# A change to a kernel

A Trainium2 kernel in raw Bass. Each change is traced through the code before it is run; then its result is given, and at the end why.

## The inputs

From the reference program:

~~~python
D_MODEL = 1024
BATCH = 1
SEQ = 512
DEPTH = 1
DEC_BATCH = 1
DEC_SEQ = 64
PAST_LEN = 1024
CHUNK = 64
N_META = 16
POOL_W = D_MODEL // 2
POOL_WINDOWS = (2, 4, 8, 16)
N_POOL_GROUPS = len(POOL_WINDOWS)
POOL_GC = POOL_W // N_POOL_GROUPS
POOL_STATE = max(POOL_WINDOWS) - 1
SB_HEADS = 8
SB_HEAD_DIM = 64
ATTN_W = SB_HEADS * SB_HEAD_DIM
QBLOCK = 128
D_FF = 4 * D_MODEL
IN_W = POOL_W + 3 * ATTN_W + 2 * D_MODEL
LN_EPS = 1e-5
ALPHA = (2.0 * DEPTH) ** 0.25
BETA_INIT = (8.0 * DEPTH) ** -0.25
SB_SCALE = SB_HEAD_DIM ** -0.5
kernel_name = "hybrid_pool_stickbreak_streaming_step"
_drawn_inputs = setup_inputs
def setup_inputs(seed: int = 0) -> dict:
    key = jax.random.key(seed)
    ks = jax.random.split(key, 24)
    def nrm(k, shape, scale):
        return jax.random.normal(k, shape, jnp.float32) * scale
    return {
        "x_prompt": nrm(ks[0], (BATCH, SEQ, D_MODEL), 1.0),
        "x_sample": nrm(ks[1], (DEC_BATCH, DEC_SEQ, D_MODEL), 1.0),
        "cache_k": nrm(ks[2], (DEPTH, DEC_BATCH, PAST_LEN, SB_HEADS, SB_HEAD_DIM), 1.0),
        "cache_v": nrm(ks[3], (DEPTH, DEC_BATCH, PAST_LEN, SB_HEADS, SB_HEAD_DIM), 1.0),
        "state_pool": nrm(ks[4], (DEPTH, DEC_BATCH, POOL_STATE, POOL_W), 1.0),
        "meta": nrm(ks[5], (N_META, D_MODEL), 1.0),
        "ln_in_g": 1.0 + nrm(ks[6], (D_MODEL,), 0.05),
        "ln_in_b": nrm(ks[7], (D_MODEL,), 0.02),
        "w_in": nrm(ks[8], (DEPTH, D_MODEL, IN_W), D_MODEL ** -0.5),
        "b_in": nrm(ks[9], (DEPTH, IN_W), 0.02),
        "w_pool_grp": nrm(ks[10], (DEPTH, N_POOL_GROUPS, POOL_GC, POOL_GC), POOL_GC ** -0.5),
        "pool_scale": 1.0 + nrm(ks[11], (DEPTH, POOL_W), 0.1),
        "w_br_pool": nrm(ks[12], (DEPTH, POOL_W, D_MODEL), POOL_W ** -0.5 * BETA_INIT),
        "w_br_attn": nrm(ks[13], (DEPTH, ATTN_W, D_MODEL), ATTN_W ** -0.5 * BETA_INIT),
        "w_out": nrm(ks[14], (DEPTH, D_MODEL, D_MODEL), D_MODEL ** -0.5 * BETA_INIT),
        "b_out": nrm(ks[15], (DEPTH, D_MODEL), 0.02),
        "ln1_g": 1.0 + nrm(ks[16], (DEPTH, D_MODEL), 0.05),
        "ln1_b": nrm(ks[17], (DEPTH, D_MODEL), 0.02),
        "w_mlp1": nrm(ks[18], (DEPTH, D_MODEL, D_FF), D_MODEL ** -0.5 * BETA_INIT),
        "b_mlp1": nrm(ks[19], (DEPTH, D_FF), 0.02),
        "w_mlp2": nrm(ks[20], (DEPTH, D_FF, D_MODEL), D_FF ** -0.5 * BETA_INIT),
        "b_mlp2": nrm(ks[21], (DEPTH, D_MODEL), 0.02),
        "ln2_g": 1.0 + nrm(ks[22], (DEPTH, D_MODEL), 0.05),
        "ln2_b": nrm(ks[23], (DEPTH, D_MODEL), 0.02),
    }
def setup_inputs(seed=0):
    import zlib
    import numpy as np
    out = dict(_drawn_inputs(seed))
    spreads = {}
    factors = {'cache_k': 8.0,
     'cache_v': 3.957,
     'state_pool': 4.142,
     'ln_in_b': 2.737,
     'pool_scale': 3.919,
     'b_out': 3.435,
     'ln1_b': 2.84,
     'b_mlp1': 6.828,
     'b_mlp2': 3.356,
     'ln2_b': 2.912}
    for name, (base, spread) in spreads.items():
        noise = np.random.default_rng([zlib.crc32(name.encode()), seed]).standard_normal(out[name].shape)
        drawn = base * np.exp(spread * noise) if base else spread * noise
        out[name] = __import__('jax').numpy.asarray(drawn.astype(out[name].dtype))
    for name, factor in factors.items():
        out[name] = (out[name] * factor).astype(out[name].dtype)
    return out
~~~

## The kernel

This version passes the check below. Parts that the changes do not touch are left out, as marked.

~~~python
from contextlib import ExitStack
import concourse.bass as bass
from concourse import mybir
F32 = mybir.dt.float32
F32R = mybir.dt.float32r
BF16 = mybir.dt.bfloat16
ALU = mybir.AluOpType
ACT = mybir.ActivationFunctionType
P = 128
D_MODEL, META, SEQ, DEC, PAST = 1024, 16, 512, 64, 1024
HEADS, HD = 8, 64
ATTN_W, POOL_W, D_FF = HEADS * HD, 512, 4096
POOL_WINDOWS = (2, 4, 8, 16)
STATE = max(POOL_WINDOWS) - 1
T = META + SEQ + DEC
TA = SEQ + DEC
HT, HA = T // 2, TA // 2
KC = D_MODEL // P
PAIRS = HEADS // 2
# ... lines 20 to 51 left out
F_AT = [{f: n for n, f in enumerate(f_order(s))} for s in range(2)]
# ... lines 53 to 58 left out
QS = [max(0, P * b - META) for b in range(5)]
QW = [SEQ - q for q in QS]
SLOTS = 4
TAIL = T - P
SAMPLE_BLOCKS = [(8, 7, 6), (5, 4, 3), (2, 1, 0)]
ITEMS = 3 + HEADS
ZS = 3 * BANK
LATE_AT, LATE_W = {2: 0, 3: QW[2], 4: QW[2] + QW[3]}, QW[2] + QW[3] + QW[4]
EARLY_AT, EARLY_W = {0: 0, 1: BANK}, BANK + QW[1]
SP_LATE = 2 * EARLY_W
# ... lines 69 to 93 left out
LAG = 4
UP = META + SEQ
UT = UP + STATE + DEC
def bank_pieces(dst, n):
    at = 0
    while at < n:
        w = min(n - at, BANK - (dst + at) % BANK)
        yield dst + at, at, w
        at += w
def encoder_step(nc, x, wstream, w2_d, vecs_d, bv_d, kc_d, vc_d, state_d, wpool_d, y_out, k_out, v_out, s_out):
    with ExitStack() as ctx:
        base = 16512
        def sb(name, shape, dt, at):
            return nc.alloc_sbuf_tensor_at(name, [P] + shape, dt, offset=base + 4 * at)
# ... lines 108 to 112 left out
        h_hi = sb("h_hi", [KC, T], F32R, 8192)
        h_lo = sb("h_lo", [KC, T], F32R, 12928)
# ... lines 115 to 122 left out
        mask_new = sb("mask_new", [HEADS, DEC], BF16, 18824)
# ... lines 124 to 128 left out
        kcache = sb("kcache", [PAIRS, PAST], F32, A0)
        vcache = sb("vcache", [8, ATTN_W], F32, A0 + 4096)
        gates = sb("gates", [2, KC, TA], F32, A0)
        k_t = sb("k_t", [PAIRS, T], F32, A0 + 9216)
        q_t = sb("q_t", [PAIRS, SEQ], F32, A0 + 11584)
        q_s = sb("q_s", [HEADS, DEC], F32, A0 + 13632)
# ... lines 135 to 163 left out
        stay_hi = [sb(f"stay_hi{i}", [2, UNIT], F32R, A0 + at) for i, at in enumerate((4608, 9216, 18432))]
        stay_lo = [sb(f"stay_lo{i}", [2, UNIT], F32R, A0 + at + 2 * UNIT) for i, at in enumerate((4608, 9216, 18432))]
        r1 = sb("r1", [KC, TA], F32, A0)
        sum1, sumsq1, var1, rstd1, mean1 = (
            sb(name, [TA], F32, A0 + 27968 + i * TA)
            for i, name in enumerate(("sum1", "sumsq1", "var1", "rstd1", "mean1")))
# ... lines 170 to 175 left out
        sum2, sumsq2, var2, rstd2, mean2 = (
            sb(name, [TA], F32, A0 + 23040 + i * TA)
            for i, name in enumerate(("sum2", "sumsq2", "var2", "rstd2", "mean2")))
# ... lines 179 to 184 left out
        r0 = sb("r0", [KC, T], F32, A0 + 18752)
        rstd0, guess0 = (sb(name, [T], F32, A0 + 23488 + i * T) for i, name in enumerate(("rstd0", "guess0")))
        mean0 = sb("mean0", [HT], F32, A0 + 23488 + 2 * T)
        pair0 = sb("pair0", [KC // 2, HT], F32, A0 + 23488 + 3 * T)
        sq0 = sb("sq0", [KC, T], F32, A0 + 23488 + 5 * T)
# ... lines 190 to 243 left out
        class Norm:
# ... lines 245 to 266 left out
            def cols(self, h):
                return slice(h * self.hw, (h + 1) * self.hw)
# ... lines 269 to 275 left out
        def vec(col):
            return vecs[:, bass.ds(col, 1)]
# ... lines 278 to 282 left out
        def half0(h):
            return slice(h * HT, (h + 1) * HT)
# ... lines 285 to 326 left out
        def half(h):
            return slice(h * HA, (h + 1) * HA)
# ... lines 329 to 353 left out
        def both_sp(t, late, a, b):
            at, w = (SP_LATE, LATE_W) if late else (0, EARLY_W)
            return t[:, at:at + 2 * w].rearrange("p (e n) -> p e n", e=2)[:, :, a:b]
# ... lines 357 to 364 left out
        def _(sp):
# ... lines 366 to 381 left out
            sp.dma_start(kcache[:, :, :], kc_d).then_inc(kc_in, 16)
# ... lines 383 to 424 left out
        def _(pe):
            def split_ready(q4, j):
                pe.wait_ge(lo_split, 4 * q4 + j + 1)
            def product(out, j, k, hi, lo, first, last):
                w_h, w_l = whi[:, j % SPLIT, bass.ts(k, P)], wlo[:, j % SPLIT, bass.ts(k, P)]
# ... lines 430 to 432 left out
            def linear(q4, j, n, hi, lo, col, hw, chunk0=0, chunk_ready=None, part=(True, True)):
# ... lines 434 to 438 left out
                def mm(h, k):
                    c = slice(col + h * hw, col + (h + 1) * hw)
# ... lines 441 to 443 left out
                    free(h)
                    for k in range(KC):
                        if chunk_ready is not None:
                            chunk_ready(k, h)
                        last = mm(h, k)
                    if h == 0 and closes:
                        last.then_inc(half_done, 1)
                last.then_inc(unit_done, 1)
            def linear_pair(u, n, hi, lo, col, hw, chunk_ready=None, between=None):
                def mm(e, h, k):
                    c = slice(col + h * hw, col + (h + 1) * hw)
                    return product(lin[:, e, 0:hw], u + e, k, hi[:, k, c], lo[:, k, c], k == 0, k == KC - 1)
                for h in range(2):
                    if chunk_ready is None:
                        steps = [(e, k) for e in range(2) for k in range(KC)]
                    else:
                        steps = [(0, k) for k in range(LAG)]
                        for k in range(LAG, KC):
                            steps += [(0, k), (1, k - LAG)]
                        steps += [(1, k) for k in range(KC - LAG, KC)]
                    for e, k in steps:
                        if k == 0:
                            if h == 0:
                                split_ready((u + e) // 4, (u + e) % 4)
                            if n + h:
                                pe.wait_ge(bank_free[e], n + h)
                        if chunk_ready is not None and e == 0:
                            chunk_ready(k, h)
                        last = mm(e, h, k)
                        if k == KC - 1:
                            last.then_inc(unit_done if h else half_done, 1)
                        if (h, e, k) == (1, 0, 2) and between is not None:
                            between()
            def norm_shift(ln, h):
                pe.matmul(ln.shift_bank(h), inv_d[:, :], ln.r[:, 0, ln.cols(h)], start=True, stop=True)\
                    .then_inc(ln.s["shift_mm"], 1)
            def norm_sums(ln, h):
                c = ln.cols(h)
                if ln.direct:
                    pe.wait_ge(ln.s["sum"], ln.direct - 1)
                    pe.matmul(ln.mean_bank(h), inv_d[:, :], ln.sum[:, 0, c], start=True, stop=False)
                    pe.wait_ge(ln.s["sumsq"], ln.direct - 1)
                    pe.matmul(ln.sq_bank(h), inv_d[:, :], ln.sumsq[:, 0, c], start=True, stop=False)
                for i, k in enumerate(range(ln.direct, KC)):
                    pe.wait_ge(*ln.d_ready(h, i))
                    pe.matmul(ln.mean_bank(h), inv_d[:, :], ln.r[:, k, c], start=(k == 0), stop=(k == KC - 1))
                    pe.wait_ge(*ln.count("half_sq", h, i + 1))
                    pe.matmul(ln.sq_bank(h), inv_d[:, :], ln.sq[:, k % 2, c], start=(k == 0), stop=(k == KC - 1))\
                        .then_inc(ln.s["terms"], 1)
            def warm():
                pe.matmul(lin[:, 1, 0:P], inv_d[:, :], inv_d[:, :], start=True, stop=True)
            def square_sum(h, slot, first, last):
                op = pe.matmul(r0_sq(h), inv_d[:, :], sq0[:, slot, half0(h)], start=first, stop=last)
                if last:
                    op.then_inc(n0_terms, 1)
            pe.wait_ge(made, 1)
            for _ in range(WARM):
                warm()
            for p in range(KC // 2):
                pe.wait_ge(pair_added, p + 1)
                op = pe.matmul(r0_mean(0), inv_d[:, :], pair0[:, p, :], start=p == 0, stop=p == KC // 2 - 1)
            op.then_inc(n0_summed, 1)
            def half1_sum(k):
                pe.wait_ge(x_in[1][k // 2], 16)
                return pe.matmul(r0_mean(1), inv_d[:, :], r0[:, k, half0(1)], start=k == 0, stop=k == KC - 1)
            for k in range(EARLY0):
                half1_sum(k)
            for n, k in enumerate(SQ_ACT0):
                pe.wait_ge(n0_sq, n + 1)
                square_sum(0, k, n == 0, False)
            pe.wait_ge(n0_sq_v, 3)
            square_sum(0, SQ_DVE0[0], False, True)
            for k in range(EARLY0, KC):
                op = half1_sum(k)
            op.then_inc(n0_summed, 1)
            def keys_half(m, h, k):
                w_h, w_l = key_home(m)
                out, c = lin[:, m % 2, 0:HT], half0(h)
                pe.wait_ge(n0_hi, KC * h + k + 1)
                pe.matmul(out, w_h[:, bass.ts(k, P)], h_hi[:, k, c], start=k == 0, stop=False)
                pe.matmul(out, w_l[:, bass.ts(k, P)], h_hi[:, k, c], start=False, stop=False)
                pe.wait_ge(n0_lo, KC * h + k + 1)
                return pe.matmul(out, w_h[:, bass.ts(k, P)], h_lo[:, k, c], start=False, stop=k == KC - 1)
            def keys_pair(m0, h, between=None):
                done = unit_done if h else half_done
                for k in range(KC + LAG):
                    if k < KC:
                        if k == 0:
                            pe.wait_ge(lo_split, m0 + 1)
                            if 2 * h + m0 // 2:
                                pe.wait_ge(bank_free[0], N_K + 2 * h + m0 // 2)
                        last = keys_half(m0, h, k)
                        if k == KC - 1:
                            last.then_inc(done, 1)
                    if k >= LAG:
                        if k == LAG:
                            pe.wait_ge(lo_split, m0 + 2)
                            if 2 * h + m0 // 2:
                                pe.wait_ge(bank_free[1], N_K + 2 * h + m0 // 2)
                        last = keys_half(m0 + 1, h, k - LAG)
                        if k == KC + LAG - 1:
                            last.then_inc(done, 1)
                    if between is not None and 1 <= k <= KC:
                        between(k - 1)
            def square_sum1(k):
                pe.wait_ge(n0_sq, len(SQ_ACT0) + k + 1)
                square_sum(1, k, k == 0, k == KC - 1)
            keys_pair(0, 0, square_sum1)
            keys_pair(2, 0)
            keys_pair(0, 1)
            keys_pair(2, 1)
            for m in range(4):
                linear(1, m, N_Q + m, h_hi, h_lo, META, HA)
            def values(j):
                split_ready(2, j)
                last_unit = j == 3
                steps = ([(c, t) for t in V_ORDER for c in range(2)] if last_unit else
                         [(c, t) for c in range(2) for t in range(5)])
                for c, t in steps:
                    k = 2 * j + c
                    m_h = whi[:, j % SPLIT, bass.ts(c, ATTN_W)]
                    m_l = wlo[:, j % SPLIT, bass.ts(c, ATTN_W)]
                    t0 = min(t * P, TAIL)
                    hi, lo = h_hi[:, k, t0:t0 + P], h_lo[:, k, t0:t0 + P]
                    pe.matmul(v_bank(t), hi, m_h, start=(k == 0), stop=False)
                    pe.matmul(v_bank(t), hi, m_l, start=False, stop=False)
                    last = pe.matmul(v_bank(t), lo, m_h, start=False, stop=(k == KC - 1))
                    if last_unit and c == 1 and t != V_ORDER[-1]:
                        last.then_inc(v_done, 1)
                last.then_inc(unit_done, 1)
            def linear_half(u, h):
                if u < U_GATE:
                    n, col, hw = N_U + u - U_U, 0, HT
                else:
                    n, col, hw = N_GATE + u - U_GATE, META, HA
                if h == 0:
                    split_ready(u // 4, u % 4)
                if u == U_U:
                    pe.wait_ge(v_ready, V_ORDER.index(2 + h) + 1)
                pe.wait_ge(bank_free[h], n)
                c = slice(col + h * hw, col + (h + 1) * hw)
                for k in range(KC):
                    last = product(lin[:, h, 0:hw], u, k, h_hi[:, k, c], h_lo[:, k, c], k == 0, k == KC - 1)
                last.then_inc(half_done if h == 0 else unit_done, 1)
            def scores(i):
                if i == 0:
                    pe.wait_ge(kc_in, 16)
                    pe.wait_ge(made, 11)
                    pe.wait_ge(consts, 1)
                else:
                    pe.wait_ge(w_done, 2 * i)
                if i < 3:
                    for p in range(PAIRS):
                        if i == 0:
                            pe.wait_ge(bank_free[0], N_Q + p + 1)
                            pe.wait_ge(bank_free[1], N_Q + p + 1)
                        for pos, b in enumerate(SAMPLE_BLOCKS[i]):
                            keys = k_t[:, p, TAIL:T] if b == 8 else kcache[:, p, bass.ts(b, P)]
                            last = pe.matmul(z[:, pos, bass.ts(p, P)], keys, q_s[:, 2 * p:2 * p + 2, :],
                                             start=(p == 0), stop=(b != 8), skip_group_check=True)
                    if i == 0:
                        last = pe.matmul(z[:, 0, :], ident[:, :], mask_new[:, :, :].rearrange("p h q -> p (h q)"),
                                         start=False, stop=True, skip_group_check=True)
                    last.then_inc(qk_done, 1)
                    return
                pair, blocks = (i - 3) // 2, (2, 3, 4) if is_late(i) else (1, 0)
                for n, b in enumerate(blocks):
                    k0 = min(b * P, TAIL)
                    for e in range(2):
                        rows, at = slice(64 * e, 64 * e + 64), z_of(e, b)
                        pe.matmul(zf[:, at:at + QW[b]], k_t[rows, pair, k0:k0 + P], q_t[rows, pair, QS[b]:SEQ],
                                  start=at % BANK == 0, stop=True, skip_group_check=True)
                for b in blocks:
                    mask = mask_diag[:, META:P] if b == 0 else mask_diag[:, :] if b < 4 else mask_tail[:, :]
                    for e in range(2):
                        at = z_of(e, b)
                        last = pe.matmul(zf[:, at:at + mask.shape[-1]], ident[:, :], mask,
                                         start=False, stop=True, skip_group_check=True)
                last.then_inc(qk_done, 1)
            def subtract(dst, stationary, src, n):
                for d, at, w in bank_pieces(dst, n):
                    for part in (sp_hi, sp_lo):
                        last = pe.matmul(zf[:, d:d + w], stationary[:, :], part[:, src + at:src + at + w],
                                         start=False, stop=True, skip_group_check=True)
                return last
            def suffix_sums(i):
                if i < 3:
                    for p in range(3):
                        pe.wait_ge(splo_done, pieces_before(i) + p + 1)
                        last = subtract(p * BANK, tri_r, split_at(i, p), BANK)
                        if i or p:
                            last = subtract(p * BANK, below_r, split_at(*((i, p - 1) if p else (i - 1, 2))), BANK)
                    last.then_inc(tri_done, 1)
                    return
                late, w = is_late(i), LATE_W if is_late(i) else EARLY_W
                for p in range(2):
                    pe.wait_ge(splo_done, pieces_before(i) + p + 1)
                    for b in ((4, 3), (2,))[p] if late else ((1,), (0,))[p]:
                        for e in range(2):
                            dst = z_of(e, b)
                            if b < 4:
                                last = subtract(dst, tri_r, sp_of(e, b), QW[b])
                            if b < 3:
                                last = subtract(dst + QS[b + 1] - QS[b], below_r, sp_of(e, b + 1), QW[b + 1])
                            if b >= 3:
                                const = tri if b == 4 else below
                                at, src = dst + QS[4] - QS[b], e * w + LATE_AT[4]
                                last = pe.matmul(zf[:, at:at + QW[4]], const[:, :], sa[:, src:src + QW[4]],
                                                 start=False, stop=True, skip_group_check=True)
                    last.then_inc(tri_done, 1)
            def weighted_values(i):
                pe.wait_ge(w_done, 2 * i + 1)
                if i < 3:
                    if i == 0:
                        pe.wait_ge(vc_in, 16)
                        pe.wait_ge(v_ready, 1)
                    for pos, b in enumerate(SAMPLE_BLOCKS[i]):
                        if pos == 1:
                            pe.wait_ge(w_done, 2 * i + 2)
                        for p in range(PAIRS):
                            for e in range(2):
                                rows, at = slice(64 * e, 64 * e + 64), p * P + 64 * e
                                vals = v_t[:, 4, at:at + HD] if b == 8 else vcache[:, b, at:at + HD]
                                last = pe.matmul(small[rows, at:at + DEC], vals,
                                                 sa[:, pos * BANK + at:pos * BANK + at + DEC],
                                                 start=(b == 8 and p == 0), stop=(b == 0), skip_group_check=True)
                else:
                    pair, late, w = (i - 3) // 2, is_late(i), LATE_W if is_late(i) else EARLY_W
                    if i == 3:
                        pe.wait_ge(v_ready, 5)
                    if late and pair:
                        pe.wait_ge(attn_lo_done, 2 + pair)
                    for n, b in enumerate((2, 3, 4) if late else (1, 0)):
                        if n == 1:
                            pe.wait_ge(w_done, 2 * i + 2)
                        for e in range(2):
                            rows, src = slice(64 * e, 64 * e + 64), e * w + (LATE_AT if late else EARLY_AT)[b]
                            vals = v_t[:, b, pair * P + 64 * e:pair * P + 64 * e + 64]
                            last = pe.matmul(pair_out[rows, QS[b]:SEQ], vals, sa[:, src:src + QW[b]],
                                             start=b == 2, stop=b == 0, skip_group_check=True)
                last.then_inc(pv_done, 1)
            def pool_group(s):
                pe.wait_ge(pooled, 1)
# ... lines 687 to 693 left out
                else:
                    for g in range(4):
                        last = pe.matmul(small[:, bass.ts(g, DEC)], wpool[:, g, :], u_t[:, g, UP + STATE:UT],
                                         start=(g == 0), stop=True, skip_group_check=True)
# ... lines 698 to 741 left out
            def kept(out, home, k, hi, lo, first, last):
                w_h, w_l = home[0][:, bass.ts(k, P)], home[1][:, bass.ts(k, P)]
# ... lines 744 to 776 left out
            def mlp1_kept(j, h, k):
                c = slice(META + h * HA, META + (h + 1) * HA)
# ... lines 779 to 789 left out
            for k in range(KC + LAG):
# ... lines 791 to 797 left out
                if k >= LAG:
                    if k == LAG:
                        pe.wait_ge(bank_free[1], N_MLP1[0] + 2)
                    last = mlp1_kept(1, 1, k - LAG)
# ... lines 802 to 811 left out
            def winograd(s):
                for g in range(GROUPS):
                    for q in range(OPS):
# ... lines 815 to 821 left out
                        for i in range(PRS):
# ... lines 823 to 825 left out
                            w_h, w_l = home[0][:, bass.ts(i, P)], home[1][:, bass.ts(i, P)]
                            pe.matmul(out, w_h, f_op(f, i, 0), start=opens and i == 0, stop=False,
                                      skip_group_check=True)
                            pe.matmul(out, w_h, f_op(f, i, 1), start=False, stop=False, skip_group_check=True)
                            last = pe.matmul(out, w_l, f_op(f, i, 0), start=False, stop=i == PRS - 1,
                                             skip_group_check=True)
# ... lines 832 to 851 left out
            def end_half(m, h):
# ... lines 853 to 857 left out
                for k in range(KC):
# ... lines 859 to 861 left out
                    w_h, w_l = home[0][:, bass.ts(k, P)], home[1][:, bass.ts(k, P)]
# ... lines 863 to 883 left out
        def _(act):
# ... lines 885 to 905 left out
            def square_chunk(ln, k, par):
# ... lines 907 to 911 left out
                nc.scalar.activation(ln.sq[:, par, :], ln.r[:, bass.ds(k, 1), :], ACT.Square)\
# ... lines 913 to 965 left out
            def key_out(m, h):
# ... lines 967 to 970 left out
                nc.scalar.activation(k_t[:, m, half0(h)], lin[:, m % 2, 0:HT], ACT.Identity,
# ... lines 972 to 1020 left out
            def exponential(i, p):
                a, b = pieces(i)[p]
                at = sa[:, a:b] if i < 3 else both(sa, i, a, b)
                act.wait_ge(abs_done, pieces_before(i) + p + 1)
                nc.scalar.activation(at, at, ACT.Exp, scale=-1.0).then_inc(expn_done, 1)
            def logarithm(i, p):
                a, b = pieces(i)[p]
                at = sa[:, a:b] if i < 3 else both(sa, i, a, b)
                act.wait_ge(expn_done, pieces_before(i) + p + 1)
                nc.scalar.activation(at, at, ACT.Ln, bias=1.0).then_inc(ln_done, 1)
# ... lines 1031 to 1044 left out
            def sums_hi(i):
                for p, (a, b) in enumerate(pieces(i)):
# ... lines 1047 to 1052 left out
                    at = split_at(i, p)
                    out, src = ((sp_hi[:, at:at + b - a], sa[:, a:b]) if i < 3 else
# ... lines 1055 to 1066 left out
            def head_out_hi(i):
# ... lines 1068 to 1070 left out
                if i == 2:
                    for e in range(2):
                        rows = slice(64 * e, 64 * e + 64)
                        src = small[rows, :].rearrange("p (c n) -> p c n", c=PAIRS)[:, :, 64 * e:64 * e + 64]
                        nc.scalar.activation(attn_hi[rows, :, SEQ:TA], src, ACT.Copy).then_inc(attn_hi_done, 1)
# ... lines 1076 to 1132 left out
            def residual_hi(m):
                act.wait_ge(bank_free[0], N_BR + m + 1)
                act.wait_ge(bank_free[1], N_BR + m + 1)
                nc.scalar.activation(r1[:, m, :], h_hi[:, m, META:T].bitcast(F32), ACT.Identity,
# ... lines 1137 to 1382 left out
        def _(dve):
# ... lines 1384 to 1402 left out
            def shifted(ln, k):
                tt(ln.r[:, bass.ds(k, 1), :], ln.r[:, bass.ds(k, 1), :], ln.shift[:, 0:1, :], ALU.subtract)\
# ... lines 1405 to 1438 left out
            def norm_lo(ln, k, h):
                c = ln.cols(h)
                cc = slice(ln.col + c.start, ln.col + c.stop)
# ... lines 1442 to 1444 left out
            def scale_half(ln, h, between=None):
                for k in range(KC):
# ... lines 1447 to 1449 left out
                    if between is not None:
                        between(k)
# ... lines 1452 to 1533 left out
            for m in range(4):
# ... lines 1535 to 1538 left out
                for e in range(2):
                    rows = slice(64 * e, 64 * e + 64)
                    last = nc.vector.tensor_scalar(q_s[rows, 2 * m + e, :], lin[rows, 1, SEQ - HA:HA],
                                                   vecs[rows, V_BIN + C_Q + m:V_BIN + C_Q + m + 1], SB_SCALE,
                                                   ALU.add, ALU.mult)
                last.then_inc(bank_free[1], 1)
            def softplus(i):
# ... lines 1546 to 1554 left out
                for p, (a, b) in enumerate(pieces(i)):
                    dve.wait_ge(ln_done, n + p + 1)
                    at, src = (sa[:, a:b], zf[:, a:b]) if i < 3 else (both(sa, i, a, b), both_z(i, a, b))
                    nc.vector.scalar_tensor_tensor(out=at, in0=src, scalar=0.0, in1=at,
# ... lines 1559 to 1575 left out
            def sums_lo(i):
                for p, (a, b) in enumerate(pieces(i)):
                    dve.wait_ge(sphi_done, pieces_before(i) + p + 1)
                    at = split_at(i, p)
                    if i < 3:
                        tt(sp_lo[:, at:at + b - a], sa[:, a:b], sp_hi[:, at:at + b - a].bitcast(F32), ALU.subtract)\
# ... lines 1582 to 1585 left out
            def head_out_lo(i):
                if i == 2:
                    for e in range(2):
                        rows = slice(64 * e, 64 * e + 64)
                        dve.wait_ge(attn_hi_done, e + 1)
                        src = small[rows, :].rearrange("p (c n) -> p c n", c=PAIRS)[:, :, 64 * e:64 * e + 64]
                        tt(attn_lo[rows, :, SEQ:TA], src, attn_hi[rows, :, SEQ:TA].bitcast(F32), ALU.subtract)\
# ... lines 1593 to 1610 left out
            def pool_scale(s):
# ... lines 1612 to 1615 left out
                else:
                    for g in range(4):
                        last = nc.vector.tensor_scalar(u_t[:, g, UP + STATE:UT], small[:, bass.ts(g, DEC)],
                                                       vec(V_PSCALE + g), None, ALU.mult)
                    last.then_inc(pool_scaled, 1)
            def values_out():
                dve.wait_ge(bv_in, 16)
                for n, t in enumerate(V_ORDER):
# ... lines 1624 to 1633 left out
            for i in range(ITEMS):
# ... lines 1635 to 1650 left out
                if i == ITEMS - 1:
                    pool_lo_part(0, slice(0, SEQ), u_t[:, :, META:UP])
                    pool_lo_part(1, slice(SEQ, TA), u_t[:, :, UP + STATE:UT])
# ... lines 1654 to 1662 left out
            def residual_lo(m):
                dve.wait_ge(n1_prep1, m + 1)
                stt(out=r1[:, m, :], in0=h_lo[:, m, META:T].bitcast(F32), scalar=ALPHA, in1=r1[:, m, :],
                    op0=ALU.mult, op1=ALU.add).then_inc(n1_prep, 1)
            for m in range(8):
                for h in range(2):
                    cols = slice(h * HA, (h + 1) * HA)
# ... lines 1670 to 1723 left out
            def norm1_lo(k, h):
                cc = slice(META + h * HA, META + (h + 1) * HA)
# ... lines 1726 to 1819 left out
            def tile(s, u, h):
                n = 2 * PASS_AT[s] + 2 * u + h
                dve.wait_ge(bank_free[h], N_MLP1[s] + u + 1)
                at = 2 * (u % 2) + h
                square_of(n, relu_sq[:, at, :], relu_t[:, h, :])
                if s == 2:
                    dve.wait_ge(f_hi_done, 2 * F_TILES + 2 * u + h + 1)
                    tt(f_lo[:, u, half(h)], relu_sq[:, at, :], f_hi[:, u, half(h)].bitcast(F32), ALU.subtract)\
                        .then_inc(f_lo_done, 1)
                elif at == 1:
                    first_sum(relu_sq[:, 0, :], relu_sq[:, 1, :])
                else:
                    if at == 3:
                        other_sums(s, u // 2, relu_sq[:, 1, :], relu_sq[:, 2, :], relu_sq[:, 3, :])
                    op_f_lo(s, (B11, None, B21, B22)[at], u // 2, relu_sq[:, at, :])
# ... lines 1835 to 1984 left out
        def _(pool):
# ... lines 1986 to 2020 left out
            lead = UP - META - TAIL
            nc.gpsimd.affine_select(out=mask_tail[:, :], in_=mask_tail[:, :], compare_op=ALU.is_ge, fill=NEG,
                                    base=-lead, pattern=[[0, META]], channel_multiplier=1)
            nc.gpsimd.affine_select(out=mask_new[:, :, :], in_=mask_new[:, :, :], compare_op=ALU.is_ge, fill=NEG,
                                    base=-(P - DEC), pattern=[[0, HEADS], [0, DEC]], channel_multiplier=1)\
# ... lines 2026 to 2029 left out
            nc.gpsimd.affine_select(out=mask_new[:, :, :], in_=mask_new[:, :, :], compare_op=ALU.is_ge, fill=NEG,
                                    base=P - DEC - 1, pattern=[[0, HEADS], [1, DEC]], channel_multiplier=-1)\
                .then_inc(made, 1)
            nc.gpsimd.memset(q_s[:, :, :], 0.0).then_inc(q_zero, 1)
# ... lines 2034 to 2037 left out
            pool.dma_start(k_out, k_t[:, :, :]).then_inc(k_stored, 16)
# ... lines 2039 to 2041 left out
            pool.dma_start(v_out[4 * P:T, :], v_t[4 * P - TAIL:P, 4, :]).then_inc(v_stored, 16)
# ... lines 2043 to 2048 left out
            for g, w in enumerate(POOL_WINDOWS):
# ... lines 2050 to 2071 left out
            def add_chunk(ln, k, par):
# ... lines 2073 to 2076 left out
                nc.gpsimd.tensor_tensor(ln.sum[:, 0:1, :], ln.r[:, 0:1, :] if first else ln.sum[:, 0:1, :],
                                        ln.r[:, bass.ds(k, 1), :], ALU.add).then_inc(ln.s["sum"], 1)
# ... lines 2079 to 2140 left out
def kernel(**inputs):
# ... lines 2142 to 2161 left out
    arrays = {
        "x_t": np.concatenate([a["meta"], a["x_prompt"][0], a["x_sample"][0]]).T.reshape(KC, P, T).transpose(1, 0, 2),
        "w_stream": stream,
        "w2_sets": w2s,
        "vecs": np.concatenate([c.reshape(-1, P) for c in cols]).T,
# ... lines 2167 to 2175 left out
    outs = {"y": (P, KC, TA), "k_new": (P, PAIRS, T), "v_new": (T, ATTN_W), "state_new": (P, 4, 2 * STATE)}
# ... lines 2177 to 2180 left out
    k = got["k_new"].transpose(2, 1, 0).reshape(T, HEADS, HD)
    v = got["v_new"].reshape(T, HEADS, HD)
# ... lines 2183 to 2185 left out
~~~

## The check

Each version is built for the chip and then run in the instruction-level simulator with its race detector on. The run must end, and the outputs must be finite and agree with the reference within bounds. A version can fail by a data race, a semaphore race, a deadlock, NaN or inf, wrong values, a read of memory that it has not written, or a refusal by the build. The simulator fills memory that was never written with NaN and refuses most reads of bytes that still belong to an earlier tile.

## Change 1, to the kernel above

~~~diff
--- before.py
+++ after.py
@@ -597,10 +597,13 @@
                         if i == 0:
                             pe.wait_ge(bank_free[0], N_Q + p + 1)
                             pe.wait_ge(bank_free[1], N_Q + p + 1)
-                        for pos, b in enumerate(SAMPLE_BLOCKS[i]):
-                            keys = k_t[:, p, TAIL:T] if b == 8 else kcache[:, p, bass.ts(b, P)]
-                            last = pe.matmul(z[:, pos, bass.ts(p, P)], keys, q_s[:, 2 * p:2 * p + 2, :],
-                                             start=(p == 0), stop=(b != 8), skip_group_check=True)
+                        for n in range(2 * len(SAMPLE_BLOCKS[i])):
+                            pos, e = n % 3, n % 2
+                            b = SAMPLE_BLOCKS[i][pos]
+                            rows, at = slice(64 * e, 64 * e + 64), p * P + DEC * e
+                            keys = k_t[rows, p, TAIL:T] if b == 8 else kcache[rows, p, bass.ts(b, P)]
+                            last = pe.matmul(z[:, pos, at:at + DEC], keys, q_s[rows, 2 * p + e, :],
+                                             start=(p == 0 and n < 3), stop=(b != 8), skip_group_check=True)
                     if i == 0:
                         last = pe.matmul(z[:, 0, :], ident[:, :], mask_new[:, :, :].rearrange("p h q -> p (h q)"),
                                          start=False, stop=True, skip_group_check=True)
~~~

### Trace

1. One hunk, in `scores(i)` for `i < 3`. The matmul per (pair `p`, `pos`) with 128 contraction rows and 128 columns becomes two with 64 rows and 64 columns. It touches `z` banks 0 to 2, `k_t`, `kcache`, `q_s`, and the `start` flag. No wait or increment is added or removed.

2. Coverage of the new loop. `len(SAMPLE_BLOCKS[i])` is 3, so n runs 0..5. (pos, e) is (0,0), (1,1), (2,0), (0,1), (1,0), (2,1). All six combinations occur once. For p=0, `at` is 0 or 64; for p=3 it is 384 or 448, ending at 512. Each bank's 512 fp32 columns are filled, 2 KiB and no more.

3. Is the product unchanged? Previously the moving operand was `q_s[:, 2 * p:2 * p + 2, :]`. The DVE writes `q_s[rows, 2 * m + e, :]` only for `rows` of the same e; the other half comes from `nc.gpsimd.memset(q_s[:, :, :], 0.0)`. The dropped half therefore contributed only zeros. Output columns `p * P + DEC * e` are where head 2p+e stood before, since DEC = 64. `k_t[rows, p, TAIL:T]` has 64 rows and 128 keys, and `kcache[rows, p, bass.ts(b, P)]` matches it. Values agree.

4. Operand legality. Both SBUF operands start at partition 0 or 64 with 64 rows, giving row tile 0 or 64. The output starts at partition 0 and has 128 partitions, because the stationary operand has 128 columns. The passing item path already uses `k_t[rows, pair, ...]` with `q_t[rows, ...]` in that shape. `q_s[rows, 2 * p + e, :]` is 64 by 64. The fp32 dtypes are unchanged.

5. Accumulation bits. At p=0, `start` is true for n=0 (bank 0), n=1 (bank 1) and n=2 (bank 2). Each clears its whole bank across all four quadrants, then writes its 64 columns. n=3 writes bank 0 columns 64..127 without `start`; the bits there are clear, so it overwrites. n=4 writes bank 1 columns 0..63: bank 1 was opened by e=1, those bits are clear too, and it overwrites. n=5 does likewise in bank 2. For p=1..3 every column is fresh. The mask matmul then adds to all 512 columns of bank 0, whose bits are now set. No later `start` clears an open bank.

6. Producer waits. At i=0, `bank_free[1]` at `N_Q + p + 1` follows the DVE writes of `q_s[rows, 2 * m + e, :]` for both e, because the increment sits on the last one. `kc_in` covers `kcache`. The `k_t` reads are a subset of the former ones. At i=1 and 2, `w_done` at `2 * i` guards reuse of `z`, unchanged. `last` is n=5 of p=3, or the mask matmul at i=0. The Trainium skill's TensorE page says matmuls start and complete in program order, so one increment on the last covers the group.

7. Can two row tiles write one bank at once? The PSUM page warns that different row tiles writing one bank × quadrant together raise a collision, and that software must keep them apart. Bank 0 receives n=0 from row tile 0 and n=3 from row tile 64, so the condition must be checked for real overlap. The passing `i >= 3` path alternates e between separate `z_of(e, b)` regions, so it gives no cover here.

8. Order of n=0..5 by (row tile, bank): (0,0), (64,1), (0,2), (64,0), (0,1), (64,2), then p=1 begins (0,0). Neighbours always differ in bank. Between n=0 and n=3 stands n=2 on row tile 0, which needs the rows n=0 uses; n=3 starts after n=2 in queue order. Hence n=3 begins only after n=0 has streamed through. Same-bank writes are always three apart: n=3 to the next n=0 has n=5 on row tile 64 between them. The middle trip p=1 to p=2 and the last trip p=3 repeat this.

9. The closing `ident` matmul at i=0 uses all 128 rows, so it conflicts with both row groups and cannot run beside n=3 or n=5. At i=1 and 2, readers wait on `qk_done`, after the last matmul.

10. What remains is whether a race detector that demands a semaphore between row tiles would still object to the pair n=0 and n=3. The printed order gives spacing by occupied row groups, not a semaphore. Everything else closes: coverage, bits, zeros, waits and shapes. The riskiest new access is `z[:, pos, at:at + DEC]` from alternating row tiles; `pos, e = n % 3, n % 2` keeps concurrent ones in different banks. The forecast is a pass, with a bank conflict as the main alternative.

Verdict before the run: it passes the check (chance of passing: 64 in 100).

### Result

The version failed with a data race.

~~~text
PsumBankConflict: PSUM bank conflict (core 0): PE WRITE(z) and the earlier PE WRITE(z) both use PSUM bank 0, partitions 0-31, and nothing orders them: the earlier instruction is PE instruction #420 and engine PE is only synchronized with PE instructions through #395. PSUM collision: two Tensor Engine matmuls from different row tiles (stationary operands at SBUF partitions 0 and 64, tiling mode 64x128) write the same PSUM bank quadrant (partitions 0-127 and 0-127) without ordering. The PE array runs different row tiles of one tiling mode concurrently; on trn2 this is NRT error 1004 (PSUM_COLLISION) at 4 or more fp32 columns per matmul and silently wrong sums at 1-2 columns.
Prior Instruction I-1031 :  PE Matmult wait:S[bank_free1]>=5 out=[dt.float32@z_set:[[2560, 128], [1, 64]]] in=[dt.float32@q_s_72_set:[[512, 64], [1, 64]], dt.float32@k_t_70_set+464:[[2368, 64], [1, 128]]] start_tensor_calc=True stop_tensor_calc=False tile_size=(64, 128) tile_position=(0, 0) 
Current Instruction I-1034 :  PE Matmult out=[dt.float32@z_set+64:[[2560, 128], [1, 64]]] in=[dt.float32@q_s_72_set+32832:[[512, 64], [1, 64]], dt.float32@k_t_70_set+152016:[[2368, 64], [1, 128]]] start_tensor_calc=False stop_tensor_calc=False tile_size=(64, 128) tile_position=(64, 0) 
~~~

## Trying a fix

Steps 7 and 10 name this fault: I-1031 is n=0 (position (0, 0)) and I-1034 is n=3 (position (64, 0)), both in bank 0. Queue order, step 8's argument, does not order them; one PE semaphore between the two e passes covers all three banks.

~~~diff
--- before.py
+++ after.py
@@ -103,4 +103,5 @@
 def encoder_step(nc, x, wstream, w2_d, vecs_d, bv_d, kc_d, vc_d, state_d, wpool_d, y_out, k_out, v_out, s_out):
     with ExitStack() as ctx:
+        tile_done = ctx.enter_context(nc.semaphore())
         base = 16512
         def sb(name, shape, dt, at):
@@ -594,15 +595,17 @@
                     pe.wait_ge(w_done, 2 * i)
                 if i < 3:
-                    for p in range(PAIRS):
-                        if i == 0:
+                    for step in range(2 * PAIRS):
+                        e, p = step // PAIRS, step % PAIRS
+                        if step == PAIRS:
+                            last.then_inc(tile_done, 1)
+                            pe.wait_ge(tile_done, i + 1)
+                        if i == 0 and e == 0:
                             pe.wait_ge(bank_free[0], N_Q + p + 1)
                             pe.wait_ge(bank_free[1], N_Q + p + 1)
-                        for n in range(2 * len(SAMPLE_BLOCKS[i])):
-                            pos, e = n % 3, n % 2
-                            b = SAMPLE_BLOCKS[i][pos]
+                        for pos, b in enumerate(SAMPLE_BLOCKS[i]):
                             rows, at = slice(64 * e, 64 * e + 64), p * P + DEC * e
                             keys = k_t[rows, p, TAIL:T] if b == 8 else kcache[rows, p, bass.ts(b, P)]
                             last = pe.matmul(z[:, pos, at:at + DEC], keys, q_s[rows, 2 * p + e, :],
-                                             start=(p == 0 and n < 3), stop=(b != 8), skip_group_check=True)
+                                             start=(step == 0), stop=(b != 8), skip_group_check=True)
                     if i == 0:
                         last = pe.matmul(z[:, 0, :], ident[:, :], mask_new[:, :, :].rearrange("p h q -> p (h q)"),
~~~

All 12 matmuls with e=0 finish before the first with e=1, since the count i + 1 includes this item's single increment. Each bank still gets one start, and e=1 writes fresh columns. Between items, w_done at 2 * i guards the banks. The risks are the new semaphore's allocation beside left-out declarations and an unseen objection to the 128-row mask matmul, whose pattern the later items already use. A pass is likely. Chance of passing: 87 in 100.

The patched version passed the check.

The run confirms that one completion wait per item removes the report and that `ctx.enter_context(nc.semaphore())` builds beside the left-out declarations; the patched version was not run on a chip. The patch cures the fault and keeps the split into 64 rows and 64 columns. It gives up the alternation of row tiles: in each item, no e=1 matmul may overlap an e=0 one, even where their banks differ. No other printed place needs mending.

## Why change 1 failed

The deciding rule stands in the Trainium skill's PSUM page: different row tiles may not write the same PSUM bank and quadrant at the same time, and software must order them. Disjoint columns do not help, because the rule counts banks. Before the change, one matmul over 128 rows per bank and pair left no separate row tiles in this loop, and that protected it.

Two row tiles sharing a bank and quadrant did raise error 1004 on trn2, by the same page. Whether they overlap here, with two matmuls between them, was not run on a chip, so its outcome is unclear; the required ordering is missing.

The trace in hindsight. Step 8 went wrong. It gave the correct sequence (0,0), (64,1), (0,2), (64,0), then said "n=3 begins only after n=0 has streamed through". Starting after the operand has streamed in is not completion of the PSUM write, and the TensorE page has row tiles running concurrently with a drain after the stream. Completion in program order also allows two writes to overlap in time, so it supplies no ordering between row tiles.

Step 7 had cited the right warning. The printed loop shows bank 0 written from both tiles with no `wait_ge` on PE's own completion between n=0 and n=3, which was enough to forecast a failure by a bank conflict. Step 10 saw that "not a semaphore" was the gap, yet ranked it below a pass. Its claim that `pos, e = n % 3, n % 2` "keeps concurrent ones in different banks" rests on the same error as step 8, since nothing ends n=0 before n=3 begins. The patched version supplies that semaphore and passed.

The coverage, operand shapes and accumulation bits of steps 2 to 5 hold.

To carry over. When a matmul is split along its contraction into pieces that start at different partitions, here 0 and 64, list the row tile and PSUM bank of each piece. If one bank and quadrant gets writes from two row tiles of one tiling mode with no completion wait or explicit drain between them, neither disjoint columns nor queue order closes the hazard.
